# Reordering the final rows' sums of squares, scaling and stores at the end of the last down-projection group

A Trainium2 kernel in Tile, reviewed for correctness before it was run.

## The reference

~~~python
import math
import jax, jax.numpy as jnp
from jax import lax
import numpy as np
D_MODEL = 1024
BATCH = 1
SEQ = 512
DEPTH = 1
CHUNK = 64
EPS = 1e-6
A_HEADS = 8
A_DK = 128
A_DV = 256
CONV_W = 4
B_HEADS = 4
B_DK = 256
B_DV = 512
ROPE_BASE = 10000.0
D_FF = 4 * D_MODEL
A_QK = A_HEADS * A_DK
A_V = A_HEADS * A_DV
B_QK = B_HEADS * B_DK
B_V = B_HEADS * B_DV
IN_SIZES = (A_QK, A_QK, A_V, A_V, A_HEADS, A_HEADS, B_QK, B_QK, B_V, B_V, D_MODEL, D_MODEL)
D_IN = sum(IN_SIZES)
kernel_name = "hybrid_gdn_retention_sandwich_block"
def rmsnorm(x, w):
    xf = x.astype(jnp.float32)
    y = xf * lax.rsqrt(jnp.mean(xf * xf, axis=-1, keepdims=True) + EPS)
    return (y * w.astype(jnp.float32)).astype(x.dtype)
def l2norm(x):
    xf = x.astype(jnp.float32)
    return (xf * lax.rsqrt(jnp.sum(xf * xf, axis=-1, keepdims=True) + EPS)).astype(x.dtype)
def _split_cols(t, sizes):
    out, start = [], 0
    for s in sizes:
        out.append(t[..., start:start + s])
        start += s
    return out
def causal_depthwise_conv(x, w):
    k_taps, s = w.shape[0], x.shape[1]
    xp = jnp.pad(x, ((0, 0), (k_taps - 1, 0), (0, 0)))
    y = xp[:, 0:s] * w[0]
    for j in range(1, k_taps):
        y = y + xp[:, j:j + s] * w[j]
    return y
def rotary(t, positions):
    d = t.shape[-1]
    inv_freq = ROPE_BASE ** (-jnp.arange(0, d, 2, dtype=jnp.float32) / d)
    ang = positions.astype(jnp.float32)[:, None] * inv_freq[None, :]
    cos = jnp.cos(ang)[None, :, None, :]
    sin = jnp.sin(ang)[None, :, None, :]
    t1, t2 = t[..., :d // 2], t[..., d // 2:]
    return jnp.concatenate([t1 * cos - t2 * sin, t1 * sin + t2 * cos], axis=-1).astype(t.dtype)
def to_chunks(t):
    b, s, h = t.shape[:3]
    t = t.reshape(b, s // CHUNK, CHUNK, h, *t.shape[3:])
    return jnp.moveaxis(t, 3, 1)
def from_chunks(t):
    t = jnp.moveaxis(t, 1, 3)
    return t.reshape(t.shape[0], t.shape[1] * t.shape[2], *t.shape[3:])
def chunk_gated_delta_rule(q, k, v, beta, g):
    dtype = v.dtype
    q, k, v = (to_chunks(t.astype(jnp.float32)) for t in (q, k, v))
    beta, g = (to_chunks(t.astype(jnp.float32)) for t in (beta, g))
    g_cum = jnp.cumsum(g, axis=-1)
    idx = jnp.arange(CHUNK)
    causal = idx[:, None] >= idx[None, :]
    strict = idx[:, None] > idx[None, :]
    decay = jnp.exp(jnp.where(causal, g_cum[..., :, None] - g_cum[..., None, :], -jnp.inf))
    k_beta = k * beta[..., None]
    lower = jnp.where(strict, jnp.einsum('bhncd,bhnmd->bhncm', k_beta, k) * decay, 0.0)
    eye = jnp.broadcast_to(jnp.eye(CHUNK, dtype=jnp.float32), lower.shape)
    t_inv = lax.linalg.triangular_solve(lower, eye, left_side=True, lower=True, unit_diagonal=True)
    u = jnp.einsum('bhncm,bhnme->bhnce', t_inv, v * beta[..., None])
    w = jnp.einsum('bhncm,bhnmd->bhncd', t_inv, k_beta * jnp.exp(g_cum)[..., None])
    attn = jnp.where(causal, jnp.einsum('bhncd,bhnmd->bhncm', q, k) * decay, 0.0)
    q_exp = q * jnp.exp(g_cum)[..., None]
    g_last = g_cum[..., -1:]
    k_dec = k * jnp.exp(g_last - g_cum)[..., None]
    last_dec = jnp.exp(g_last[..., 0])
    def step(state, inp):
        qe, ww, uu, aqk, kd, ld = inp
        v_new = uu - jnp.einsum('bhck,bhkv->bhcv', ww, state)
        o = jnp.einsum('bhck,bhkv->bhcv', qe, state) + jnp.einsum('bhcm,bhmv->bhcv', aqk, v_new)
        state = state * ld[..., None, None] + jnp.einsum('bhck,bhcv->bhkv', kd, v_new)
        return state, o
    b, h = q.shape[0], q.shape[1]
    state0 = jnp.zeros((b, h, q.shape[-1], v.shape[-1]), jnp.float32)
    xs = tuple(jnp.moveaxis(t, 2, 0) for t in (q_exp, w, u, attn, k_dec, last_dec))
    _, o = lax.scan(step, state0, xs)
    return from_chunks(jnp.moveaxis(o, 0, 2)).astype(dtype)
def chunk_retention(q, k, v):
    dtype = v.dtype
    q, k, v = (to_chunks(t.astype(jnp.float32)) for t in (q, k, v))
    h = q.shape[1]
    log_gamma = jnp.log1p(-jnp.exp2(-5.0 - jnp.arange(h, dtype=jnp.float32)))
    pos = jnp.arange(CHUNK, dtype=jnp.float32)
    dist = jnp.abs(pos[:, None] - pos[None, :])
    intra = jnp.exp(log_gamma[:, None, None] * dist)
    scores = jnp.einsum('bhncd,bhnmd->bhncm', q, k) * intra[None, :, None]
    o_intra = jnp.einsum('bhncm,bhnme->bhnce', scores, v)
    q_dec = jnp.exp(log_gamma[:, None] * (pos + 1.0))[None, :, :, None]
    k_dec = jnp.exp(log_gamma[:, None] * (CHUNK - 1.0 - pos))[None, :, :, None]
    chunk_dec = jnp.exp(log_gamma * CHUNK)[None, :, None, None]
    def step(state, inp):
        qc, kc, vc = inp
        o = jnp.einsum('bhcd,bhde->bhce', qc * q_dec, state)
        state = state * chunk_dec + jnp.einsum('bhcd,bhce->bhde', kc * k_dec, vc)
        return state, o
    state0 = jnp.zeros((q.shape[0], h, q.shape[-1], v.shape[-1]), jnp.float32)
    xs = tuple(jnp.moveaxis(t, 2, 0) for t in (q, k, v))
    _, o_inter = lax.scan(step, state0, xs)
    o = o_intra + jnp.moveaxis(o_inter, 0, 2)
    return from_chunks(o).astype(dtype)
def hybrid_layer(x, n_mix_pre, n_mix_post, n_mlp_pre, n_mlp_post, w_in, conv_a, a_log, dt_bias,
                 norm_a, norm_b, w_br_a, w_br_b, w_out, w_up, w_down):
    b, s, _ = x.shape
    xn = rmsnorm(x, n_mix_pre)
    proj = xn @ w_in
    qa, ka, va, za, beta_logit, a_dt, qb, kb, vb, gb, gate_a, gate_b = _split_cols(proj, IN_SIZES)
    qkv = jax.nn.silu(causal_depthwise_conv(jnp.concatenate([qa, ka, va], axis=-1), conv_a))
    qa, ka, va = _split_cols(qkv, (A_QK, A_QK, A_V))
    qa = l2norm(qa.reshape(b, s, A_HEADS, A_DK)) * (A_DK ** -0.5)
    ka = l2norm(ka.reshape(b, s, A_HEADS, A_DK))
    va = va.reshape(b, s, A_HEADS, A_DV)
    beta = jax.nn.sigmoid(beta_logit)
    g = -jnp.exp(a_log) * jax.nn.softplus(a_dt + dt_bias)
    oa = chunk_gated_delta_rule(qa, ka, va, beta, g)
    oa = rmsnorm(oa, norm_a) * jax.nn.silu(za.reshape(b, s, A_HEADS, A_DV))
    ya = oa.reshape(b, s, A_V) @ w_br_a
    positions = jnp.arange(s)
    qb = rotary(qb.reshape(b, s, B_HEADS, B_DK), positions)
    kb = rotary(kb.reshape(b, s, B_HEADS, B_DK), positions) * (B_DK ** -0.5)
    vb = vb.reshape(b, s, B_HEADS, B_DV)
    ob = chunk_retention(qb, kb, vb)
    ob = rmsnorm(ob, norm_b.reshape(B_HEADS, B_DV)) * jax.nn.silu(gb.reshape(b, s, B_HEADS, B_DV))
    yb = ob.reshape(b, s, B_V) @ w_br_b
    mix = (jax.nn.sigmoid(gate_a) * ya + jax.nn.sigmoid(gate_b) * yb) @ w_out
    x = x + rmsnorm(mix, n_mix_post)
    hn = rmsnorm(x, n_mlp_pre)
    ff = jnp.square(jax.nn.relu(hn @ w_up)) @ w_down
    return x + rmsnorm(ff, n_mlp_post)
def setup_inputs(seed: int = 0) -> dict:
    key = jax.random.key(seed)
    ks = jax.random.split(key, 16)
    L = DEPTH
    def nrm(k, shape, fan_in):
        return jax.random.normal(k, shape, jnp.float32) * fan_in ** -0.5
    def gain(k, shape):
        return 1.0 + 0.05 * jax.random.normal(k, shape, jnp.float32)
    x = jax.random.normal(ks[0], (BATCH, SEQ, D_MODEL), jnp.float32)
    dt = jnp.exp(jax.random.uniform(ks[8], (L, A_HEADS), jnp.float32,
                                    minval=math.log(1e-3), maxval=math.log(1e-1)))
    dt_bias = dt + jnp.log(-jnp.expm1(-dt))
    a_log = jnp.log(jax.random.uniform(ks[9], (L, A_HEADS), jnp.float32, minval=1.0, maxval=16.0))
    return {
        "x": x,
        "norm_mix_pre": gain(ks[1], (L, D_MODEL)),
        "norm_mix_post": gain(ks[2], (L, D_MODEL)),
        "norm_mlp_pre": gain(ks[3], (L, D_MODEL)),
        "norm_mlp_post": gain(ks[4], (L, D_MODEL)),
        "w_in": nrm(ks[5], (L, D_MODEL, D_IN), D_MODEL),
        "conv_a": nrm(ks[6], (L, CONV_W, 2 * A_QK + A_V), CONV_W),
        "a_log": a_log,
        "dt_bias": dt_bias,
        "norm_a": gain(ks[7], (L, A_DV)),
        "norm_b": gain(ks[10], (L, B_V)),
        "w_br_a": nrm(ks[11], (L, A_V, D_MODEL), A_V),
        "w_br_b": nrm(ks[12], (L, B_V, D_MODEL), B_V),
        "w_out": nrm(ks[13], (L, D_MODEL, D_MODEL), D_MODEL),
        "w_up": nrm(ks[14], (L, D_MODEL, D_FF), D_MODEL),
        "w_down": nrm(ks[15], (L, D_FF, D_MODEL), D_FF),
    }
def reference(x, norm_mix_pre, norm_mix_post, norm_mlp_pre, norm_mlp_post, w_in, conv_a, a_log,
              dt_bias, norm_a, norm_b, w_br_a, w_br_b, w_out, w_up, w_down):
    for l in range(DEPTH):
        x = hybrid_layer(x, norm_mix_pre[l], norm_mix_post[l], norm_mlp_pre[l], norm_mlp_post[l],
                         w_in[l], conv_a[l], a_log[l], dt_bias[l], norm_a[l], norm_b[l],
                         w_br_a[l], w_br_b[l], w_out[l], w_up[l], w_down[l])
    return x
_drawn_inputs = setup_inputs
def setup_inputs(seed=0):
    import zlib
    import numpy as np
    out = dict(_drawn_inputs(seed))
    spreads = {}
    factors = {}
    for name, (base, spread) in spreads.items():
        noise = np.random.default_rng([zlib.crc32(name.encode()), seed]).standard_normal(out[name].shape)
        drawn = base * np.exp(spread * noise) if base else spread * noise
        out[name] = __import__('jax').numpy.asarray(drawn.astype(out[name].dtype))
    for name, factor in factors.items():
        out[name] = (out[name] * factor).astype(out[name].dtype)
    return out
~~~

## The kernel before

This version passed the check below.

Parts that the change does not touch are left out, as marked.

~~~python
import itertools
from contextlib import ExitStack
import numpy as np
import concourse.bass as bass
import concourse.tile as tile
from concourse import mybir
from concourse._compat import with_exitstack
F32 = mybir.dt.float32
F32R = mybir.dt.float32r
I32 = mybir.dt.int32
BF16 = mybir.dt.bfloat16
AF = mybir.ActivationFunctionType
ALU = mybir.AluOpType
PSUM = bass.MemoryType.PSUM
DRAM = bass.MemoryType.DRAM
P = 128
T = 512
D = 1024
EPS = 1e-6
OFF_QA, OFF_KA, OFF_VA, OFF_ZA = 0, 1024, 2048, 4096
OFF_BA = 6144
OFF_QB, OFF_KB, OFF_VB, OFF_GB = 6160, 7184, 8208, 10256
OFF_GA, OFF_GBR = 12304, 13328
JOBS_FROM, JOB_US = 70.0, 8.5
SMALL_US, CONV_US, TOK_US, PK_US, INV_US, DB_US = 10.5, 6.5, 2.5, 2.0, 46, 1.2
VT_US, KS_US, PX_US, PC_US, GATE_US, FEAT_US, INV_PRIO, CONV_PRIO, SMALL_PRIO, KEY_PRIO, DECAY_US, AHEAD, TR_US, REC_PRIO, OUT_PRIO, SUM_PRIO = 2.5, 2.4, 3.5, 2.4, 11.0, 1.0, 0, 600, 800, 600, 20.0, 700, 2.2, 900, 900, 300
DFF = 4096
REST = 860.0, 985.0
# ... lines 29 to 52 left out
def hybrid_block_kernel(ctx: ExitStack, tc: tile.TileContext, a: dict, out: bass.AP):
# ... lines 54 to 58 left out
    cp = ctx.enter_context(tc.tile_pool(name="cp", bufs=1))
    ring = ctx.enter_context(tc.tile_pool(name="ring", bufs=3))
# ... lines 61 to 66 left out
    act = ctx.enter_context(tc.tile_pool(name="act", bufs=2))
    sm = ctx.enter_context(tc.tile_pool(name="sm", bufs=2))
    psm = ctx.enter_context(tc.tile_pool(name="psm", bufs=4, space=PSUM))
    psx = ctx.enter_context(tc.tile_pool(name="psx", bufs=4, space=PSUM))
    dr = ctx.enter_context(tc.tile_pool(name="dr", bufs=2, space=DRAM))
# ... lines 72 to 81 left out
    def weights(src, k0, nk, c0, ncols, keep=None, paced=True):
# ... lines 83 to 85 left out
        raw = pool.tile([P, 1024], F32, tag=tag, name="raw", bufs=2)
# ... lines 87 to 121 left out
    def split_weights(raw, n, nk, keep=None, ahead=200):
        if keep is None:
            hi = ring.tile([P, 1024], F32R, tag="whi", name="whi")
            lo = ring.tile([P, 1024], F32R, tag="wlo", name="wlo")
# ... lines 126 to 134 left out
    class BlockSums:
        def __init__(self, src, c1, c2, tag, full=True):
# ... lines 137 to 140 left out
            self.t = {i: dr.tile([P, 4, 512], F32, tag=f"{tag}{i}", name="sums", bufs=1) for i in self.made}
# ... lines 142 to 162 left out
    def block_raw(block):
        n = next(loads)
        pool, tag = raw_pools[n % len(raw_pools)]
        raw = pool.tile([P, 1024], F32, tag=tag, name="raw", bufs=2)
# ... lines 167 to 192 left out
    def bank(pool):
        if pool is psx:
            return [psx.tile([P, T], F32, tag="dl", name="dl", bufs=3) for _ in range(2)]
        return [psm.tile([P, T], F32, tag="mm", name="mm") for _ in range(2)]
# ... lines 197 to 273 left out
    def feature_major(src, xs, c0, ncols, kts, krow0=0, keeps=None, kept=None):
        nf = ncols // P
        pss = [psm.tile([P, xs[0].shape[2]], F32, tag="mm", name="mm") for _ in range(nf)]
# ... lines 277 to 296 left out
    def token_major(src, lhs, c0, kts, krow0=0):
        pss = [psm.tile([P, T], F32, tag="mm", name="mm") for _ in range(4)]
# ... lines 299 to 314 left out
    def rsqrt(xv, n, name):
        yi = sm.tile([P, n], I32, tag=f"rs_i{n}", name="rs_i")
        y = sm.tile([P, n], F32, tag=f"rs_{name}", name="rs_y")
        t = sm.tile([P, n], F32, tag=f"rs_t{n}", name="rs_t")
# ... lines 319 to 328 left out
    cmat = cp.tile([P, 2 * P], F32, name="cmat")
    ident, tri = cmat[:, 0:P], cmat[:, P : 2 * P]
    ab = cp.tile([P, 16], F32, name="ab")
    ones = cp.tile([P, P], F32, name="ones")
    vecs = cp.tile([P, 18], F32, name="vecs")
    convw = cp.tile([P, P], F32, name="convw")
# ... lines 335 to 337 left out
    xs = [act.tile([P, 8, T], F32R, tag="actT", name="actT") for _ in range(2)]
    eg = cp.tile([P, 4, 8], F32, name="eg")
    neg_eg = cp.tile([P, 4, 8], F32, name="neg_eg")
    egl = cp.tile([P, 4, 8], F32, name="egl")
    beta = cp.tile([P, 4, 8], F32, name="beta")
    neg_g = cp.tile([P, 4, 8], F32, name="neg_g")
    def root_steps(v):
        y, t = (sm.tile([P, 1], F32, tag=n, name=n) for n in ("nr_y", "nr_t"))
# ... lines 346 to 350 left out
        )
    def root_of_minus_half(v, pin=lambda ins: ins):
        y, steps = root_steps(v)
        for step in steps:
            pin(step())
        return y
    def rows_to_features(xn, t, dst):
        tt = slice(t * P, (t + 1) * P)
        for half in range(2):
            ps = psx.tile([P, 4, P], F32, tag="dl", name="tr", bufs=3)
# ... lines 361 to 367 left out
    pf = forms.enter_context(tc.tile_pool(name="pf", bufs=1))
# ... lines 369 to 377 left out
    def two_halves(pool, name, tag, n, width):
        return Halves(n, [
            pf.tile([P, 2048], F32, tag=tag, name=name)[:, : n * width].rearrange("p (n w) -> p n w", n=n),
            pool.tile([P, n, width], F32, name=name),
        ])
    delta_rule = ExitStack()
    pa = delta_rule.enter_context(tc.tile_pool(name="pa", bufs=1))
# ... lines 385 to 387 left out
    rinv = pa.tile([P, 32], F32, name="rinv")
    br = pa.tile([P, 32], F32, name="br")
    brd = pa.tile([P, 32], F32, name="brd")
    for i in range(2):
        nc.gpsimd.memset(rt.tiles[i], 0.0)
    with tc.tile_pool(name="xp", bufs=2) as xp:
        warm = xp.tile([P, T], BF16, name="warm", bufs=1)
        nc.vector.memset(warm, 0.0)
        nc.vector.memset(ones, 1.0)
        first = xp.tile([1, 1], F32, name="first", bufs=1)
        nc.scalar.activation(first, ones[0:1, 0:1], AF.Sqrt)
        nc.scalar.dma_start(cmat[:, 0:P], a["c_mat"][:, 0:P])
        nrow = xp.tile([8, P], F32, name="nrow", bufs=1)
        nc.scalar.dma_start(nrow, a["norm_mix_pre"][0].rearrange("(k c) -> k c", c=P))
        pw = psm.tile([P, T], F32, tag="mm", name="warm")
# ... lines 403 to 405 left out
        k_acc = cp.tile([P, 4, D], F32R, tag="acc", name="keep")
        kept = [(k_acc[:, 2 * i, :], k_acc[:, 2 * i + 1, :]) for i in range(2)]
        for _ in range(2):
            w = act.tile([P, 2, D], F32R, tag="og", name="keep")
            kept.append((w[:, 0, :], w[:, 1, :]))
        xts, raws = [], []
        for pair in range(2):
            for t in (2 * pair, 2 * pair + 1):
                xt = xp.tile([P, D], F32, tag="x", name="x", bufs=4)
                nc.sync.dma_start(xt, x_d[t * P : (t + 1) * P, :])
                xts.append(xt)
            for j in (2 * pair, 2 * pair + 1):
                raw = xp.tile([P, 1024], F32, tag="kraw", name="kraw", bufs=4)
# ... lines 419 to 426 left out
        wf = xp.tile([P, 8], F32, name="wf", bufs=1)
        pv = psx.tile([P, 4, P], F32, tag="dl", name="tr", bufs=3)
# ... lines 429 to 431 left out
        def squares(t):
            v = xp.tile([P, 1], F32, tag="xv", name="xv")
            junk = xp.tile([P, D], BF16, tag="junk", name="junk")
# ... lines 435 to 439 left out
        def normed(t, y, engines):
            xn = xp.tile([P, D], F32, tag="xn", name="xn")
# ... lines 442 to 448 left out
        def banks(n):
            return [psx.tile([P, 2, 256], F32, tag="dl", name="tr", bufs=3) for _ in range(n)]
# ... lines 451 to 474 left out
        pss = banks(3) + [psx.tile([P, 2, 256], F32, tag="tr", name="tr", bufs=1)]
# ... lines 476 to 483 left out
        first_keys = [psm.tile([P, T], F32, tag="mm", name="mm") for _ in range(4)]
# ... lines 485 to 500 left out
        vecs_in = xp.tile([P, P], F32, name="vecs_in")
# ... lines 502 to 504 left out
        conv_in = xp.tile([P, P], F32, name="conv_in")
# ... lines 506 to 522 left out
        raw = ring.tile([P, 1024], F32, tag="raw", name="raw", bufs=2).rearrange("p (k c) -> p k c", k=8)
        nc.sync.dma_start(raw, w_in[:, OFF_BA : OFF_BA + P].rearrange("(k p) c -> p k c", p=P))
        next(loads)
        ba_w = ring.tile([P, 1024], F32R, tag="whi", name="whi").rearrange("p (k c) -> p k c", k=8)
# ... lines 527 to 549 left out
        pba = psx.tile([P, T], F32, tag="tr", name="pba", bufs=1)
# ... lines 551 to 562 left out
        pv = psx.tile([P, 4, P], F32, tag="dl", name="tr", bufs=3)
# ... lines 564 to 567 left out
    pa2 = delta_rule.enter_context(tc.tile_pool(name="pa2", bufs=1))
    class Clock:
# ... lines 570 to 594 left out
        def ready(self, wait):
            if isinstance(wait, str):
                return self.events.get(wait, float("inf"))
            return wait
        def step(self, item):
            try:
                w = next(item[1])
# ... lines 602 to 634 left out
    def product_features(src, xs, c0, ncols, kts, krow0, finish):
        nf = ncols // P
        pss = [psm.tile([P, T], F32, tag="mm", name="mm") for _ in range(nf)]
# ... lines 638 to 655 left out
    def product_tokens(src, c0, kts, finish):
        pss = [psm.tile([P, T], F32, tag="mm", name="mm") for _ in range(4)]
        for k0 in range(0, kts, 2):
            clock.vector(1.2)
            wh, wl = weights(src, k0, 2, c0, 512)
            for t in range(4):
                tt = slice(t * P, (t + 1) * P)
# ... lines 663 to 672 left out
    def token_bank():
        return psx.tile([P, 4, P], F32, tag="tr", name="tr", bufs=1)
    def chain_bank():
        return psx.tile([P, 4, P], F32, tag="dl", name="dl", bufs=3)
    scratch = pa2.tile([P, T + 16], F32, tag="vn", name="scratch")
    g_d = dr.tile([32, P], F32, tag="g", name="g_d", bufs=1)
# ... lines 679 to 681 left out
    def small_chain():
        baT = pa2.tile([32, T], F32, tag="st", name="baT")
# ... lines 684 to 693 left out
        with tc.high_priority(SMALL_PRIO):
# ... lines 695 to 706 left out
            ea = scratch[:, 256:264]
            tc.keep_in_program_order(nc.scalar.activation(ea, ab[:, 0:8], AF.Exp))
            nc.vector.scalar_tensor_tensor(um1, u, -1.0, e, ALU.add, ALU.subtract)
            nc.vector.reciprocal(u, u)
# ... lines 711 to 727 left out
        nc.scalar.copy(g_rows, pg[0:32, 2, :])
        nc.gpsimd.dma_start(g_d, g_rows)
        nc.vector.tensor_scalar(by_head(neg_g), sums, -1.0, None, ALU.mult)
        nc.scalar.activation(by_head(eg), sums, AF.Exp)
        nc.scalar.activation(by_head(egl), totals, AF.Exp)
        nc.vector.tensor_scalar(neg_eg, eg, -1.0, None, ALU.mult)
        for g4 in range(2):
            gb = pa2.tile([P, 16, P], F32, tag="vt", name="gb", bufs=2)
            rows = g_d[16 * g4 : 16 * g4 + 16].rearrange("n t -> (n t)")
            nc.gpsimd.dma_start(gb.rearrange("p n t -> p (n t)"), rows.partition_broadcast(P))
            nc.gpsimd.affine_select(
                gb, gb, pattern=[[0, 16], [1, P]], compare_op=ALU.is_ge, fill=-1e30, base=0, channel_multiplier=-1
            )
# ... lines 741 to 749 left out
    def gated_features(o_t, norms, tb=None):
        og = [act.tile([P, 4, T], F32R, tag="og", name="og") for _ in range(2)]
        for f in range(4):
            ps = psx.tile([P, 4, P], F32, tag="tr", name="tr", bufs=1)
# ... lines 754 to 760 left out
    class Rows2:
        def __init__(self, parts):
            self.parts = parts
        def __getitem__(self, key):
            p, t, cs = key
            return self.parts[t // 2][p, t % 2, cs]
    class Rows:
        def __init__(self, rows, feature):
            self.rows, self.feature = rows, feature
        def __call__(self, t):
            return self.rows(t)
    def conv_silu(ps, ch, y, th=None):
        def tap(j):
# ... lines 774 to 790 left out
    def sum_squares(pt, dst):
        for c in range(4):
            junk = sm.tile([P, 480], BF16, tag="junk", name="junk", bufs=1)[:, :P]
# ... lines 794 to 819 left out
    def ya_filler(g2):
        def make():
            og = ogs[g2]
            for half in range(2):
                ws = []
                for pair in range(2):
                    pss = [psm.tile([P, T], F32, tag="mm", name="mm") for _ in range(2)]
# ... lines 827 to 849 left out
    with delta_rule:
        mt = acc_tile = None
        ssks = [pa2.tile([P, 16], F32, name=f"ssk{g4}") for g4 in range(2)]
# ... lines 853 to 860 left out
        def keys_chain(g4):
# ... lines 862 to 878 left out
            for i in range(4):
                h = 4 * g4 + i
                pk = psx.tile([P, 4, P], F32, tag="dl", name="dl", bufs=3)
# ... lines 882 to 893 left out
        def base_inverse():
            yield "mt0"
            mrb = act.tile([P, 2, 1024], F32, tag="og", name="mrb")
            mb, rb = mrb[:, 0, :], mrb[:, 1, :]
            mb3 = mb.rearrange("p (c m) -> p m c", m=32)
            rb3 = rb.rearrange("p (c i) -> p c i", c=32)
            nc.gpsimd.memset(rb, 0.0)
            nc.gpsimd.memset(rb[:, 0:1024:33], 1.0)
            tmp = pa2.tile([P, 256], F32, tag="vn", name="tmp")
            rn = act.tile([P, 32, 64], F32, tag="og", name="rn")
# ... lines 904 to 906 left out
            with tc.high_priority(INV_PRIO):
# ... lines 908 to 913 left out
                nc.vector.transpose(mb.rearrange("p (c m) -> p c m", m=32), diag.rearrange("p n c -> p c n"))
                nc.gpsimd.memset(rn[:, :, 32:64], 0.0)
                for j in range(31):
                    nr, ni = 31 - j, j + 1
# ... lines 918 to 940 left out
        def double_blocks():
# ... lines 942 to 944 left out
            def bank(n):
                return psx.tile([P, T], F32, tag="dl", name="dl", bufs=3).rearrange("p (n c) -> p n c", n=n)
# ... lines 947 to 989 left out
        def value_chain(g2, f, pss):
# ... lines 991 to 993 left out
            yield clock.vector(2.1, 0.9) + CONV_US
            early = g2 < 2 and f % 2
            if not early:
                yield from clock.bank()
            pt = to_tokens(vt[:, f].rearrange("p c n -> p (c n)"), chain_bank if early else token_bank)
            if not early:
                clock.tr = clock.now + TR_US
            n = 4 * (h0 + f // 2)
# ... lines 1002 to 1006 left out
        def query_chain(g2, pss):
            h0 = 2 * g2
            qf = qfs[g2] = pa2.tile([P, 2, T], F32, tag="qf", name="qf", bufs=3)
            ssq = pa2.tile([P, 8], F32, tag="ssq", name="ssq", bufs=3)
# ... lines 1011 to 1014 left out
            for hh in range(2):
# ... lines 1016 to 1019 left out
                pk = psx.tile([P, 4, P], F32, tag="dl", name="dl", bufs=3)
                for c in range(4):
                    cs = slice(c * P, (c + 1) * P)
                    clock.matmul(pk[:, c, :], kf[:, h, cs], qf[:, hh, cs], start=True, stop=True)
                at = dall[:, 4 * h : 4 * h + 4, :]
                with tc.high_priority(KEY_PRIO):
                    nc.vector.tensor_tensor(at, pk, at, ALU.mult)
                yield clock.vector(0.7, 0.2) + VT_US
            rq = rqs[g2] = pa2.tile([P, 8], F32, tag="rq", name="rq", bufs=3)
# ... lines 1029 to 1031 left out
        def value_filler(g2):
            def make():
                vts[g2] = pa2.tile([P, 4, 4, P], F32, tag="vt", name="vt", bufs=2)
# ... lines 1035 to 1050 left out
        def gate_filler(g2):
            def make():
                zz = zzs[g2] = pa2.tile([P, 4, T], F32, tag="zz", name="zz")
# ... lines 1054 to 1059 left out
        def late_gates_filler():
            z2 = zzs[2] = pa2.tile([P, 4, T], F32, tag="zz", name="zz")
            parts = pa2.tile([P, 2, T], F32, name="zz3"), pa2.tile([P, 2, T], F32, tag="qf", name="zz3", bufs=3)
# ... lines 1063 to 1083 left out
            def pair():
                return [psm.tile([P, T], F32, tag="mm", name="mm") for _ in range(2)]
# ... lines 1086 to 1124 left out
        def recurrence(g2):
            vt, qf, rq = vts[g2], qfs[g2], rqs[g2]
            h0 = 2 * g2
            sso = pa2.tile([P, 8], F32, tag="sso", name="sso")
            state = pa2.tile([P, 4, P], F32, tag="st", name="st")
            for c in range(4):
                cs = slice(c * P, (c + 1) * P)
                nn = [4 * (h0 + hh) + c for hh in range(2)]
                vx = vt[:, :, c, :]
                hs = [slice(0, 2), slice(2, 4)]
                if c:
                    ks = chain_bank()
                    for hh in range(2):
                        clock.matmul(ks[:, hs[hh], :], kf[:, h0 + hh, cs], state[:, hs[hh], :], start=True, stop=True)
                    with tc.high_priority(REC_PRIO):
                        for hh in range(2):
                            nc.vector.scalar_tensor_tensor(
                                vx[:, hs[hh], :], ks[:, hs[hh], :], neg_eg[:, c, h0 + hh : h0 + hh + 1], vx[:, hs[hh], :],
                                ALU.mult, ALU.add,
                            )
                    t1 = clock.now
                    qs = chain_bank()
                    for hh in range(2):
                        clock.matmul(qs[:, hs[hh], :], qf[:, hh, cs], state[:, hs[hh], :], start=True, stop=True)
                    yield KS_US - (clock.now - t1)
                px = chain_bank()
                for hh in range(2):
                    clock.matmul(px[:, hs[hh], :], rt[:, nn[hh], :], vx[:, hs[hh], :], start=True, stop=True)
                vn = pa2.tile([P, 4, P], F32, tag="vn", name="vn")
                with tc.high_priority(REC_PRIO):
                    for w, scale in ((vx, brd), (vn, br))[c == 3 :]:
                        for hh in range(2):
                            nc.scalar.activation(w[:, hs[hh], :], px[:, hs[hh], :], AF.Copy, scale=scale[:, nn[hh] : nn[hh] + 1])
                yield PX_US
                if c < 3:
                    pc = chain_bank()
                    for hh in range(2):
                        clock.matmul(pc[:, hs[hh], :], kd[:, 3 * (h0 + hh) + c, :], vx[:, hs[hh], :], start=True, stop=True)
                    with tc.high_priority(REC_PRIO):
                        if c:
                            for hh in range(2):
                                nc.vector.scalar_tensor_tensor(
                                    state[:, hs[hh], :], state[:, hs[hh], :], egl[:, c, h0 + hh : h0 + hh + 1], pc[:, hs[hh], :],
                                    ALU.mult, ALU.add,
                                )
# ... lines 1170 to 1172 left out
                if c:
                    with tc.high_priority(OUT_PRIO):
                        for hh in range(2):
                            nc.scalar.activation(
                                vx[:, hs[hh], :], qs[:, hs[hh], :], AF.Copy, scale=eg[:, c, h0 + hh : h0 + hh + 1]
                            )
                po = chain_bank()
                for hh in range(2):
                    clock.matmul(po[:, hs[hh], :], dall[:, nn[hh], :], vn[:, hs[hh], :], start=True, stop=True)
                with tc.high_priority(OUT_PRIO):
                    if c:
# ... lines 1184 to 1186 left out
                for hh in range(2):
                    junk = sm.tile([P, 480], BF16, tag="junk", name="junk", bufs=1)[:, :256].rearrange("p (a n) -> p a n", a=2)
                    nc.scalar.activation(
                        junk, vx[:, hs[hh], :], AF.Square, accum_out=sso[:, 4 * hh + c : 4 * hh + c + 1]
                    )
                yield PC_US - (clock.now - t1)
            v = pa2.tile([P, 8], F32, tag="ov", name="ov")
# ... lines 1194 to 1196 left out
            rstd = pa2.tile([P, 8], F32, tag="rstd", name="rstd", bufs=2)
            nc.vector.tensor_tensor(rstd, rsqrt(v, 8, "o"), rq, ALU.mult)
            rows_of[g2] = rstd
        def gate_chain(g2):
# ... lines 1201 to 1213 left out
            og = ogs[g2] = [act.tile([P, 4, T], F32R, tag="og", name="og") for _ in range(2)]
# ... lines 1215 to 1230 left out
        def feature_sums():
            x = pf.tile([P, 2, 4, 256], F32, tag="f3", name="full")
            y = pf.tile([P, 2, 4, 256], F32, tag="f2", name="full")
            z = pa2.tile([P, 2, T], F32, tag="qf", name="full", bufs=3)
            def form(i):
                return pf.tile([P, 2, 4, 256], F32R, tag=f"f{(0, 1, 3, 2)[i]}", name="xsum")
# ... lines 1237 to 1249 left out
        def first_keys_filler():
            ths = pa2.tile([P, 4, T], F32, tag="zz", name="th")
# ... lines 1252 to 1257 left out
        def second_keys_filler():
            ths = act.tile([P, 4, T], F32, tag="og", name="th")
# ... lines 1260 to 1266 left out
        clock.start(small_chain())
        for step in first_keys_filler():
            while any(clock.ready(c[0]) <= clock.now for c in clock.chains):
                clock.step(next(c for c in clock.chains if clock.ready(c[0]) <= clock.now))
        acc = cp.tile([P, 8, T], F32, tag="acc", name="acc")
        mt = acc.rearrange("p k t -> p (k t)").rearrange("p (n c) -> p n c", c=P)
# ... lines 1273 to 1299 left out
    with tc.tile_pool(name="pb", bufs=1) as pb_:
        rope = pb_.tile([P, 2, T], F32, name="rope")
# ... lines 1302 to 1304 left out
        ya_d = dr.tile([P, 4, D], F32, tag="ya", name="ya_d", bufs=1)
        def tmp(name):
            return pb_.tile([P, T], F32, tag="tm", name=name, bufs=8)
# ... lines 1308 to 1333 left out
        def scores(h, rows):
            dec = pb_.tile([P, T], F32, tag="dec", name="dec", bufs=2)
            nc.scalar.dma_start(dec, a["c_decay"][h])
            pss = feature_major(w_in, xs, OFF_QB + h * 256, 256, 8)
            og = features(h - 1, rows) if rows else None
            qs, ks = (pb_.tile([P, 2, 2, T], F32R, tag=nm, name=nm) for nm in ("qr", "kr"))
            qs, ks = [qs[:, 0], qs[:, 1]], [ks[:, 0], ks[:, 1]]
# ... lines 1341 to 1345 left out
            sall = pb_.tile([P, 2560], F32R, tag="s", name="s")
            done = 0
            for i in range(4):
                t0 = min(i * P, 256)
                n = T - t0
                ps = psx.tile([P, T], F32, tag="dl", name="dl", bufs=3)
# ... lines 1352 to 1368 left out
            return scs, og
        def features(h, rows):
            return gated_features(rows, lambda f: nb[:, 4 * h + f : 4 * h + f + 1])
        def outputs(h, scs):
            vs = [pb_.tile([P, 4, T], F32R, tag=f"vr{i}", name="vr") for i in range(2)]
            gs = pb_.tile([P, 4, T], F32, tag="kr", name="gs")
# ... lines 1375 to 1380 left out
            o = pb_.tile([P, 4, T], F32, tag="qr", name="o")
            ss = pb_.tile([P, 4], F32, tag="oss", name="oss")
            for j in range(4):
                ps = psx.tile([P, T], F32, tag="dl", name="dl", bufs=3)
# ... lines 1385 to 1395 left out
            v = pb_.tile([P, 4], F32, tag="ov", name="ov")
            nc.vector.tensor_scalar(v, ss, 1.0 / 512, EPS, ALU.mult, ALU.add)
            rstd = rsqrt(v, 4, "b")
            for t in range(4):
                nc.scalar.mul(o[:, t, :], o[:, t, :], rstd[:, t : t + 1])
            return Rows(None, lambda t, f: o[:, t, f * P : (f + 1) * P])
        def gate_unit(sums, off, gated):
# ... lines 1403 to 1410 left out
            seven(w_in, off, off + 512, sums, token_product(quarters), tmp, out)
        rows = None
        for h in range(4):
            scs, og = scores(h, rows)
            if h == 0:
                def gate_a(t, half, src):
# ... lines 1417 to 1424 left out
            else:
                for half, pss in branch_partial(w_br[1], og, 4 * (h - 1)):
                    for t in range(4):
# ... lines 1428 to 1430 left out
                        else:
                            nc.vector.tensor_tensor(dst, dst, pss[t], ALU.add)
            rows = outputs(h, scs)
        og = features(3, rows)
        ya, gates = [], []
        for i in range(2):
            ya.append(pb_.tile([P, 2, D], F32, tag=f"vr{i}", name="ya"))
            kept = nc.scalar.dma_start(ya[i], ya_d[:, 2 * i : 2 * i + 2, :])
            gates.append(pb_.tile([P, 2, D], F32, tag=("qr", "kr")[i], name="tb"))
        def gate_b(t, half, src):
            hs = slice(half * 512, half * 512 + 512)
            tb = gates[t // 2][:, t % 2, hs]
            nc.scalar.activation(tb, src, AF.Tanh, scale=0.5)
            if t < 2:
                return
            m = acc_rows(t, half)
            nc.vector.scalar_tensor_tensor(m, tb, 1.0, m, ALU.add, ALU.mult)
            nc.vector.tensor_tensor(m, m, ya[t // 2][:, t % 2, hs], ALU.add)
        gate_unit(gb_sums, OFF_GBR, gate_b)
        kept = []
        for i in (1, 0, 3, 2):
            if i != 2:
                w = pf.tile([P, 2, D], F32R, tag=f"f{i}", name="keep")
            else:
                w = pb_.tile([P, 2560], F32R, tag="s", name="keep")[:, 0:2048].rearrange("p (a c) -> p a c", a=2)
            kept.append(weights(w_br[1], 12 + len(kept), 1, 0, D, (w[:, 0, :], w[:, 1, :])))
        mix = [act.tile([P, 8, T], F32R, tag="actT", name="actT") for _ in range(2)]
        for pair in (1, 0):
            pss = [[psm.tile([P, T], F32, tag="mm", name="mm") for _ in range(2)] for _ in range(2)]
            for i in range(2):
                t = 2 * pair + i
                tt = slice(t * P, (t + 1) * P)
                for half in range(2):
                    hs = slice(half * 512, half * 512 + 512)
                    for kt in range(4):
                        mm3(
                            pss[i][half], [o[:, kt, tt] for o in og], [w[:, 0, hs] for w in kept[kt]], kt == 0, kt == 3
                        )
                    m = gates[pair][:, i, hs]
                    total = pss[i][half]
                    if t < 2:
                        rest, total = ya[t // 2][:, t % 2, hs], acc_rows(t, half)
                        nc.vector.tensor_tensor(total, total, pss[i][half], ALU.add)
                    else:
# ... lines 1475 to 1477 left out
                    ps = psx.tile([P, 4, P], F32, tag="dl", name="tr", bufs=3)
# ... lines 1479 to 1485 left out
    with tc.tile_pool(name="pm", bufs=1) as pm:
        rows_in = []
        def broadcast_row(vec, tag):
            w = pm.tile([P, D], F32, tag=tag, name=tag)
            rows_in.append(nc.gpsimd.dma_start(w, vec.partition_broadcast(P)))
            return w
        wpost = broadcast_row(a["norm_mix_post"][0], "post")
        wmlp = broadcast_row(a["norm_mlp_pre"][0], "wmlp")
        x2 = acc.rearrange("p k t -> p (k t)").rearrange("p (t d) -> p t d", t=4)
        hn = [pm.tile([P, 8, T], F32R, tag=f"hn{i}", name="hn") for i in range(2)]
        def row_tiles(src, lhs, krow0, keeps, done, order):
            kept = {}
            for tiles in order:
                pss = [[psm.tile([P, T], F32, tag="mm", name="mm") for _ in range(2)] for _ in tiles]
                def product(i, half, kt):
                    wh, wl = kept[kt]
                    hs = slice(half * 512, half * 512 + 512)
                    mm3(pss[i][half], lhs(kt, tiles[i]), (wh[:, 0, hs], wl[:, 0, hs]), kt == 0, kt == 7)
                if len(tiles) == 2:
                    for kt in range(8):
# ... lines 1506 to 1515 left out
                for i, t in enumerate(tiles):
                    done(t, pss[i])
        hss = [slice(half * 512, half * 512 + 512) for half in range(2)]
        def norm_halves(parts):
            ss = sm.tile([P, 2], F32, tag="nh_s", name="nh_s")
            v = sm.tile([P, 2], F32, tag="nh_v", name="nh_v")
            for half, (p, then) in enumerate(parts):
                junk = pm.tile([P, 512], BF16, tag="junk", name="junk")
# ... lines 1524 to 1526 left out
            nc.vector.scalar_tensor_tensor(v[:, 1:2], ss[:, 1:2], -0.5 / D, v[:, 0:1], ALU.mult, ALU.add)
            return root_of_minus_half(v[:, 1:2])
        def add_normed(t, parts, w, order=(0, 1)):
            fw = pm.tile([P, D], F32, tag="ym", name="fw", bufs=4)
            def weigh(i):
                half = order[i]
                nc.vector.tensor_tensor(fw[:, hss[half]], parts[half], w[:, hss[half]], ALU.mult)
            y = norm_halves([(parts[half], weigh) for half in order])
            for half in range(2):
                x = x2[:, t, hss[half]]
                nc.vector.scalar_tensor_tensor(x, fw[:, hss[half]], y, x, ALU.mult, ALU.add)
            return fw
        for t in range(4):
            residual = nc.gpsimd.dma_start(x2[:, t, :], x_d[t * P : (t + 1) * P, :])
        def halves(w):
            w = w.rearrange("p k t -> p (k t)")
            return w[:, 0:1024], w[:, 1024:2048]
        def og_keeps():
            return [halves(act.tile([P, 4, T], F32R, tag="og", name="keep")) for _ in range(2)]
        def four_keeps(pool, tag):
            w = pool.tile([P, 4, D], F32R, tag=tag, name="keep")
            return [(w[:, 2 * i, :], w[:, 2 * i + 1, :]) for i in range(2)]
        def s4_keep():
            return [halves(pm.tile([P, 4, T], F32R, tag="s4", name="keep"))]
        def mix_done(t, ps):
            xn = add_normed(t, ps, wpost)
            y = norm_halves([(x2[:, t, hs], lambda half: None) for hs in hss])
            for half in range(2):
                hs = hss[half]
                nc.vector.scalar_tensor_tensor(xn[:, hs], x2[:, t, hs], y, wmlp[:, hs], ALU.mult, ALU.mult)
            rows_to_features(xn, t, hn)
        keeps = [None] * 3 + og_keeps() + s4_keep() + four_keeps(pm, "r4")
# ... lines 1559 to 1576 left out
        class Squares:
            def __init__(self, grp):
                self.r = pm.tile([P, 2, 2, 4, 256], F32, tag="r4", name="r4")
                og = [act.tile([P, 2, 4, 256], F32R, tag="og", name="ffq") for _ in range(2)]
                a2 = act.tile([P, 2, 2, 4, 256], F32R, tag="actT", name="ffq")
# ... lines 1582 to 1587 left out
                s23 = act.tile([P, 2, 2, 4, 256], F32R, tag="actT", name="ffq")
                s4 = pm.tile([P, 2, 4, 256], F32R, tag="s4", name="ffq")
# ... lines 1590 to 1617 left out
        def seven_down(grp, x):
            src = w_down[grp * D : (grp + 1) * D, :]
            plain, summed = block_products(src, down_sums[grp], token_product(x))
            def add(th, ch, parts, op=ALU.add, new=False, prio=400):
                with tc.high_priority(prio):
                    for t in range(2):
                        dst = facc[:, 2 * th + t, hss[ch]]
                        if not new or grp:
                            nc.vector.tensor_tensor(dst, dst, parts[t], op)
                        elif op is ALU.add:
                            nc.scalar.copy(dst, parts[t])
                        else:
                            nc.scalar.mul(dst, parts[t], -1.0)
            a = bank(psx)
            plain(a, "11", 0, 0, True)
# ... lines 1633 to 1643 left out
            def s3():
                summed(a, "s3", 3, False)
                add(1, 1, a, ALU.subtract)
            for step in (s1, s2) if grp == 3 else (s2, s1, s3):
                step()
            plain(c, "s4", 1, 512, False)
            add(0, 1, c, prio=0)
            if grp < 3:
                summed(a, "22", 4, False)
                add(1, 0, a, new=True)
                return
            early = []
            for t in range(2):
                rows = Finish(t)
                for half in range(2):
                    rows.columns(512 * half, 512)
                rows.y = root_of_minus_half(rows.v[:, 1:2])
                early.append(rows)
            ws = {}
            for name, i in (("s3", 3), ("22", 4)):
                kept = pm.tile([P, 8, T], F32R, tag=f"hn{i // 4}", name="keep").rearrange("p k t -> p (k t)")
# ... lines 1665 to 1667 left out
            r, q = [Finish(2 + t) for t in range(2)]
            full, cols = slice(0, 512), (slice(0, 256), slice(256, 512))
            def last(t, c, pss, name, first):
                for ks in range(2):
                    wts = [w[:, :, c] for w in ws[name, ks]]
                    token_product(x, (t,))(pss, name, ks, wts, first)
            def add(t, c, ps, half, op=ALU.add):
                dst = facc[:, 2 + t, hss[half]][:, c]
                return nc.vector.tensor_tensor(dst, dst, ps[:, c], op)
            pin = tc.keep_in_program_order
            last(0, full, a, "s3", False)
            with tc.high_priority(400):
# ... lines 1680 to 1682 left out
            d = psm.tile([P, T], F32, tag="mm", name="mm")
            last(0, full, (d, None), "22", True)
            pin(add(0, full, d, 0))
            early[0].store_sums()
            pin(r.square(0, 512))
            pin(r.weigh(0, 512))
            pin(r.mean())
            r.y = root_of_minus_half(r.v[:, 1:2], pin)
            early[1].store_sums()
            last(1, full, a, "s3", False)
            pin(add(1, full, a[1], 1, ALU.subtract))
            pin(add(1, cols[1], a[1], 0))
            pin(q.square(512, 512))
            r.store(512, 512, nc.sync, pin)
            pin(q.weigh(512, 512))
            pin(q.mean())
            e = psm.tile([P, T], F32, tag="mm", name="mm")
            last(1, cols[1], (None, e[:, cols[1]]), "22", True)
            last(1, cols[0], (None, a[1][:, cols[0]]), "22", False)
            pin(add(1, cols[1], e, 0))
            pin(q.square(256, 256))
            pin(q.weigh(256, 256))
            pin(q.mean())
            r.store(0, 512, nc.sync, pin)
            pin(add(1, cols[0], a[1], 0))
            pin(q.square(0, 256))
            pin(q.weigh(0, 256))
            pin(q.mean())
            q.y = root_of_minus_half(q.v[:, 2:3], pin)
            for c0, n, eng in ((512, 512, nc.scalar), (256, 256, nc.sync), (0, 256, nc.scalar)):
                q.store(c0, n, eng, pin)
        class Finish:
            def __init__(self, t):
                self.t, self.fw = t, pm.tile([P, D], F32, tag="ym", name="fw", bufs=4)
                self.ss, self.v = (pm.tile([P, 3], F32, tag=n, name=n, bufs=4) for n in ("fi_s", "fi_v"))
                self.done, self.rows = 0, out[0, t * P : (t + 1) * P, :]
            def square(self, c0, n):
                junk = pm.tile([P, 512], BF16, tag="junk", name="junk")
                f, s = facc[:, self.t, c0 : c0 + n], self.ss[:, self.done : self.done + 1]
                return nc.scalar.activation(junk[:, :n], f, AF.Square, accum_out=s)
            def weigh(self, c0, n):
                cs = slice(c0, c0 + n)
                return nc.vector.tensor_tensor(self.fw[:, cs], facc[:, self.t, cs], wpost[:, cs], ALU.mult)
            def mean(self):
                i, v = self.done, self.v
                s, self.done = self.ss[:, i : i + 1], i + 1
# ... lines 1729 to 1732 left out
                return nc.vector.tensor_scalar(v[:, 0:1], s, -0.5 / D, -0.5 * EPS, ALU.mult, ALU.add)
            def columns(self, c0, n):
                self.square(c0, n)
                self.weigh(c0, n)
                self.mean()
            def store_sums(self):
                for hs in hss:
                    fw = self.fw[:, hs]
                    tc.keep_in_program_order(nc.scalar.mul(fw, fw, self.y))
                    nc.gpsimd.dma_start(self.rows[:, hs], fw, accum_op=ALU.add)
            def store(self, c0, n, eng, pin):
                cs = slice(c0, c0 + n)
                x = x2[:, self.t, cs]
                pin(nc.vector.scalar_tensor_tensor(x, self.fw[:, cs], self.y, x, ALU.mult, ALU.add))
                eng.dma_start(self.rows[:, cs], x)
        up_keeps, kept = four_keeps(pm, "facc") + four_keeps(act, "actT"), {}
        for grp in range(4):
# ... lines 1750 to 1757 left out
            if not grp:
                facc = pm.tile([P, 4, D], F32, tag="facc", name="facc")
# ... lines 1760 to 1766 left out
            if grp == 2:
                for t in range(2):
                    with tc.issue_after(latest[0].ins):
                        nc.sync.dma_start(out[0, t * P : (t + 1) * P, :], x2[:, t, :])
            seven_down(grp, sq.dst)
_INS = [
# ... lines 1773 to 1775 left out
def kernel(**inputs):
# ... lines 1777 to 1782 left out
    for name, v in given.items():
        arrays[f"in_{name}_dram"] = v
        aps[name] = nc.dram_tensor(
            f"in_{name}_dram", v.shape, mybir.dt.from_np(v.dtype), kind="ExternalInput"
        ).ap()
    out = nc.dram_tensor("out_0_dram", (1, T, D), F32, kind="ExternalOutput").ap()
# ... lines 1789 to 1793 left out
~~~

## The change

The change shortens the tail of the kernel, where the last group's down-projection is normalised, added to the residual and stored. The accumulating stores of the first two row tiles are split into single halves, so that ScalarE can interleave them with the squares of the third tile, and the third tile's stores are issued earlier. For the fourth tile both remaining column adds and squares run before the weighing and mean steps. The last weigh is slipped between the steps of the final inverse root.

~~~diff
--- before.py
+++ after.py
@@ -1682,34 +1682,39 @@
             r.columns(512, 512)
             d = psm.tile([P, T], F32, tag="mm", name="mm")
             last(0, full, (d, None), "22", True)
             pin(add(0, full, d, 0))
-            early[0].store_sums()
+            early[0].store_sum(0)
             pin(r.square(0, 512))
             pin(r.weigh(0, 512))
             pin(r.mean())
             r.y = root_of_minus_half(r.v[:, 1:2], pin)
-            early[1].store_sums()
+            early[0].store_sum(512)
+            r.store(512, 512, nc.sync, pin)
             last(1, full, a, "s3", False)
             pin(add(1, full, a[1], 1, ALU.subtract))
             pin(add(1, cols[1], a[1], 0))
             pin(q.square(512, 512))
-            r.store(512, 512, nc.sync, pin)
+            for c0 in (0, 512):
+                early[1].store_sum(c0)
+            r.store(0, 512, nc.sync, pin)
             pin(q.weigh(512, 512))
             pin(q.mean())
             e = psm.tile([P, T], F32, tag="mm", name="mm")
             last(1, cols[1], (None, e[:, cols[1]]), "22", True)
             last(1, cols[0], (None, a[1][:, cols[0]]), "22", False)
             pin(add(1, cols[1], e, 0))
             pin(q.square(256, 256))
+            pin(add(1, cols[0], a[1], 0))
+            pin(q.square(0, 256))
             pin(q.weigh(256, 256))
             pin(q.mean())
-            r.store(0, 512, nc.sync, pin)
-            pin(add(1, cols[0], a[1], 0))
-            pin(q.square(0, 256))
+            pin(q.mean())
+            q.y, steps = root_steps(q.v[:, 2:3])
+            pin(steps[0]())
             pin(q.weigh(0, 256))
-            pin(q.mean())
-            q.y = root_of_minus_half(q.v[:, 2:3], pin)
+            for step in steps[1:]:
+                pin(step())
             for c0, n, eng in ((512, 512, nc.scalar), (256, 256, nc.sync), (0, 256, nc.scalar)):
                 q.store(c0, n, eng, pin)
         class Finish:
             def __init__(self, t):
@@ -1734,13 +1739,13 @@
             def columns(self, c0, n):
                 self.square(c0, n)
                 self.weigh(c0, n)
                 self.mean()
-            def store_sums(self):
-                for hs in hss:
-                    fw = self.fw[:, hs]
-                    tc.keep_in_program_order(nc.scalar.mul(fw, fw, self.y))
-                    nc.gpsimd.dma_start(self.rows[:, hs], fw, accum_op=ALU.add)
+            def store_sum(self, c0):
+                cs = slice(c0, c0 + 512)
+                fw = self.fw[:, cs]
+                tc.keep_in_program_order(nc.scalar.mul(fw, fw, self.y))
+                nc.gpsimd.dma_start(self.rows[:, cs], fw, accum_op=ALU.add)
             def store(self, c0, n, eng, pin):
                 cs = slice(c0, c0 + n)
                 x = x2[:, self.t, cs]
                 pin(nc.vector.scalar_tensor_tensor(x, self.fw[:, cs], self.y, x, ALU.mult, ALU.add))
~~~

## The check

The check is the build for the chip, then a run in the instruction-level simulator with its race detector on. The run must end, and the outputs must be finite and agree with the reference within bounds. The ways it can end:

A. it passes
B. a data race: two accesses to the same memory (SBUF, PSUM or DRAM) that nothing orders, a PSUM bank conflict among them
C. a semaphore race: a wait that different increments can meet, or an increment or clear that is not ordered with a wait and can change what the wait sees
D. deadlock or hang: instructions wait on each other for ever, whether the build finds the cycle, the simulator stops, or the run times out
E. NaN or inf turns up in an output or on the way
F. wrong values: finite, but they differ from the reference by more than the check allows
G. a read of memory that was never written or still holds another tile's data, or an access out of bounds
H. the build refuses the kernel: no space, an operand or instruction that the hardware rules do not allow, or a check of the builder such as low-precision accumulation
I. the chip stops the program with an error

## The review, before the run

**Least trusted place: the partial sums of `q`.** `Finish` picks its sum column through a counter.

- `square` sends its accumulator output to `self.ss[:, self.done : self.done + 1]`.
- Only `mean` advances the counter, by `s, self.done = self.ss[:, i : i + 1], i + 1`.
- Each `square` must therefore be followed by its `mean` before the next `square` is traced. `columns` and the old tail keep that alternation, and the diff leaves both methods as they were.

Tracing `q` through the new tail:
1. `q.square(512, 512)`: done = 0, writes `ss[:, 0:1]`.
2. `q.mean()`: reads column 0, done becomes 1.
3. `q.square(256, 256)`: writes `ss[:, 1:2]`.
4. `q.square(0, 256)`: done is still 1, so it writes `ss[:, 1:2]` again.
5. `q.mean()`: reads column 1, done becomes 2.
6. `q.mean()`: reads `ss[:, 2:3]`, which nothing has written.

Column 1 loses the sum of columns 256 to 511, and column 2 is read without a writer. The `ss` tile is `[P, 3]` with tag `fi_s` and `bufs=4`, and there are exactly four `Finish` objects, so no earlier `Finish` filled that slot.

The tile belongs to `pm`, which opens after `pb_` has closed and probably lies over bytes of earlier pools. The simulator would then refuse the read because the bytes still belong to an earlier tile. If they were never written they hold NaN. Dependency tracking cannot repair this, because there is no producer to wait for.

**Second suspicion: slots of `nr_y`.** `sm` has two buffers, and the tail makes four roots: early[0], early[1], r, q.
- r's root needs early[0]'s slot, yet `early[0].store_sum(512)`, which still reads `early[0].y`, is now traced after r's root.
- The slot is freed by that ScalarE multiply. It depends on `early[0].fw` and `early[0].y`, not on `r.y`.
- If the pin orders instructions per engine, ScalarE runs `r.square(0, 512)` and then the multiply, while VectorE waits for the slot. There is no cycle.
- If the pin is one order across engines, this is a build-time deadlock. The definition is not shown, and per-engine order is the likelier reading.
- q's root reuses early[1]'s slot after both of its `store_sum` calls, so it is safe.

**Checked and found safe**
- `store_sum(0)` and `store_sum(512)` on both early tiles cover the same two halves as the old loop over `hss`. The accumulating DMAs still target disjoint columns.
- Their base rows are written by the `grp == 2` store to `out`, unchanged.
- `r.store(512, 512, ...)` moves earlier, but `r.columns(512, 512)` has weighed those columns and `r.y` is complete. `r.store(0, 512, ...)` follows `r.weigh(0, 512)`.
- `r` needs two sums and alternates correctly: `columns`, then square, weigh, mean. Its root reads `v[:, 1:2]`.
- `add(1, cols[0], a[1], 0)` still follows the product into `a[1][:, cols[0]]`. It also follows the earlier reads of `a[1]`, which the tracked PSUM dependencies cover. No bank is added.
- `root_steps` returns the pair `y, steps`, as `root_of_minus_half` already unpacks it. Splitting the steps around `q.weigh(0, 256)` keeps their order.
- `q.weigh(0, 256)` precedes the q stores, and the three stores cover columns 0 to 1023 once.
- No explicit semaphore is touched.

The defect is fixed at trace time and does not depend on timing. Shapes and dtypes are legal, so the build would let it through unless it checks for reads without a writer. Giving each `square` its own column index, separate from the `mean` counter, would cure it.

Chances: A 2%, B 1%, C 1%, D 8%, E 9%, F 4%, G 73%, H 2%, I 0%.

Forecast: G

## The result

The version deadlocked.

~~~text
DeadlockException: Deadlock detected!
Tile nr_y_11068 (needed by I-11070, InstActivation from kernel.py::347) is waiting for a slot of tag 'nr_y' (without tag= or offset=, a tile's tag is its name) of pool 'sm' (bufs=2); all of that tag's slots are held by nr_y_10983, nr_y_11000.
If the tiles on a line above must be live at the same time, raise bufs= for their tag or give some of them another tag.
  line 1794, in kernel: with tile.TileContext(nc) as tc:
~~~

## The repair

A later version passed the same check. Against the failing version:

~~~diff
--- before.py
+++ after.py
@@ -335,28 +335,28 @@
     na, nb = vecs[:, 0:2], vecs[:, 2:18]
     def transpose(ps, src):
         nc.tensor.transpose(ps, src, ident)
     xs = [act.tile([P, 8, T], F32R, tag="actT", name="actT") for _ in range(2)]
     eg = cp.tile([P, 4, 8], F32, name="eg")
     neg_eg = cp.tile([P, 4, 8], F32, name="neg_eg")
     egl = cp.tile([P, 4, 8], F32, name="egl")
     beta = cp.tile([P, 4, 8], F32, name="beta")
     neg_g = cp.tile([P, 4, 8], F32, name="neg_g")
-    def root_steps(v):
-        y, t = (sm.tile([P, 1], F32, tag=n, name=n) for n in ("nr_y", "nr_t"))
+    def root_steps(v, pool=None):
+        y, t = ((pool or sm).tile([P, 1], F32, tag=n, name=n, bufs=4 if pool else 2) for n in ("nr_y", "nr_t"))
         return y, (
             lambda: nc.scalar.activation(y, v, AF.Sqrt, scale=-2.0),
             lambda: nc.vector.reciprocal(y, y),
             lambda: nc.vector.scalar_tensor_tensor(t, y, y, v, ALU.mult, ALU.mult),
             lambda: nc.vector.scalar_tensor_tensor(y, t, 1.5, y, ALU.add, ALU.mult),
         )
-    def root_of_minus_half(v, pin=lambda ins: ins):
-        y, steps = root_steps(v)
+    def root_of_minus_half(v, pin=lambda ins: ins, pool=None):
+        y, steps = root_steps(v, pool)
         for step in steps:
             pin(step())
         return y
     def rows_to_features(xn, t, dst):
         tt = slice(t * P, (t + 1) * P)
         for half in range(2):
             ps = psx.tile([P, 4, P], F32, tag="dl", name="tr", bufs=3)
             for kk in range(4):
                 k = half * 4 + kk
@@ -1651,19 +1651,19 @@
             if grp < 3:
                 summed(a, "22", 4, False)
                 add(1, 0, a, new=True)
                 return
             early = []
             for t in range(2):
                 rows = Finish(t)
                 for half in range(2):
                     rows.columns(512 * half, 512)
-                rows.y = root_of_minus_half(rows.v[:, 1:2])
+                rows.y = root_of_minus_half(rows.v[:, 1:2], pool=pm)
                 early.append(rows)
             ws = {}
             for name, i in (("s3", 3), ("22", 4)):
                 kept = pm.tile([P, 8, T], F32R, tag=f"hn{i // 4}", name="keep").rearrange("p k t -> p (k t)")
                 for ks in range(2):
                     hi, lo = (kept[:, 1024 * h : 1024 * h + 1024] for h in (2 * ks, 2 * ks + 1))
                     ws[name, ks] = split_weights(down_sums[3].raw(i, ks), 1024, 2, (hi, lo))
             r, q = [Finish(2 + t) for t in range(2)]
             full, cols = slice(0, 512), (slice(0, 256), slice(256, 512))
@@ -1681,19 +1681,19 @@
                 add(0, full, a[0], 0)
             r.columns(512, 512)
             d = psm.tile([P, T], F32, tag="mm", name="mm")
             last(0, full, (d, None), "22", True)
             pin(add(0, full, d, 0))
             early[0].store_sum(0)
             pin(r.square(0, 512))
             pin(r.weigh(0, 512))
             pin(r.mean())
-            r.y = root_of_minus_half(r.v[:, 1:2], pin)
+            r.y = root_of_minus_half(r.v[:, 1:2], pin, pm)
             early[0].store_sum(512)
             r.store(512, 512, nc.sync, pin)
             last(1, full, a, "s3", False)
             pin(add(1, full, a[1], 1, ALU.subtract))
             pin(add(1, cols[1], a[1], 0))
             pin(q.square(512, 512))
             for c0 in (0, 512):
                 early[1].store_sum(c0)
             r.store(0, 512, nc.sync, pin)
@@ -1703,33 +1703,34 @@
             last(1, cols[1], (None, e[:, cols[1]]), "22", True)
             last(1, cols[0], (None, a[1][:, cols[0]]), "22", False)
             pin(add(1, cols[1], e, 0))
             pin(q.square(256, 256))
             pin(add(1, cols[0], a[1], 0))
             pin(q.square(0, 256))
             pin(q.weigh(256, 256))
             pin(q.mean())
             pin(q.mean())
-            q.y, steps = root_steps(q.v[:, 2:3])
+            q.y, steps = root_steps(q.v[:, 2:3], pm)
             pin(steps[0]())
             pin(q.weigh(0, 256))
             for step in steps[1:]:
                 pin(step())
             for c0, n, eng in ((512, 512, nc.scalar), (256, 256, nc.sync), (0, 256, nc.scalar)):
                 q.store(c0, n, eng, pin)
         class Finish:
             def __init__(self, t):
                 self.t, self.fw = t, pm.tile([P, D], F32, tag="ym", name="fw", bufs=4)
                 self.ss, self.v = (pm.tile([P, 3], F32, tag=n, name=n, bufs=4) for n in ("fi_s", "fi_v"))
-                self.done, self.rows = 0, out[0, t * P : (t + 1) * P, :]
+                self.done, self.squared, self.rows = 0, 0, out[0, t * P : (t + 1) * P, :]
             def square(self, c0, n):
                 junk = pm.tile([P, 512], BF16, tag="junk", name="junk")
-                f, s = facc[:, self.t, c0 : c0 + n], self.ss[:, self.done : self.done + 1]
+                f, s = facc[:, self.t, c0 : c0 + n], self.ss[:, self.squared : self.squared + 1]
+                self.squared += 1
                 return nc.scalar.activation(junk[:, :n], f, AF.Square, accum_out=s)
             def weigh(self, c0, n):
                 cs = slice(c0, c0 + n)
                 return nc.vector.tensor_tensor(self.fw[:, cs], facc[:, self.t, cs], wpost[:, cs], ALU.mult)
             def mean(self):
                 i, v = self.done, self.v
                 s, self.done = self.ss[:, i : i + 1], i + 1
                 if i:
                     return nc.vector.scalar_tensor_tensor(
~~~

## Which parts matter

Each of these was run through the same check:

- only the part of the repair at lines 344 to 345 (from `def root_steps(v):`) of the failing version: deadlocked, as before
- only the part of the repair at lines 1723 to 1726 (from `self.done, self.rows = 0, out[0, t * P : (t + 1) * P, :]`) of the failing version: deadlocked, as before
- the repair without its part at lines 1660 to 1660 (from `rows.y = root_of_minus_half(rows.v[:, 1:2])`) of the failing version: passed the check
- the repair without its part at lines 1690 to 1690 (from `r.y = root_of_minus_half(r.v[:, 1:2], pin)`) of the failing version: passed the check
- the repair without its part at lines 1712 to 1712 (from `q.y, steps = root_steps(q.v[:, 2:3])`) of the failing version: passed the check
- the repair without its part at lines 1723 to 1726 (from `self.done, self.rows = 0, out[0, t * P : (t + 1) * P, :]`) of the failing version: read memory that it had not written, or went out of bounds ("RuntimeError: Attempt to read data for sbuf tensor fi_s_11028 (id: 1337) accessed memory that's potentially conflicting with /   - ya_7620 (line 1437, id: 911)")

## Why

**What runs out of slots.** `root_steps` takes `nr_y` from pool `sm`, which has two buffers. The message names `nr_y_10983` and `nr_y_11000` as holders. Their ids differ by 17, and the code between two early roots creates exactly 17 items:
- `nr_y`, `nr_t` and four steps make 6.
- The three tiles of the next `Finish` make 3.
- Two `columns` calls, each with `junk`, square, weigh and mean, make 8.

So the holders are `early[0].y` and `early[1].y`. Tiles of a tag are first written in code order, and the next `nr_y` is r's. The waiter `nr_y_11068` is therefore `r.y`. Its first writer is I-11070, at line 347: `nc.scalar.activation(y, v, AF.Sqrt, scale=-2.0)`.

**Code order after the change:**
1. The early roots take both slots.
2. `early[0].store_sum(0)` reads `early[0].y`.
3. `pin(r.square(0, 512))`, the weigh and the mean follow.
4. r's root needs a slot. Its Sqrt is on ScalarE and pinned.
5. `early[0].store_sum(512)` is the last reader of `early[0].y`. It is a pinned `nc.scalar.mul`.
6. Both `early[1].store_sum(c0)` calls come later still, with the same pinned `nc.scalar.mul`.

Step 4 waits for a slot that only step 5 or step 6 can free. `keep_in_program_order` holds those ScalarE instructions behind the Sqrt, so the wait is a cycle. Before the change, `early[0].store_sums()` stood whole before r's root, and `early[1].store_sums()` before q's. Two slots sufficed.

**The repair.** The optional pool argument of `root_steps` and `root_of_minus_half` is only plumbing. The part at 344 to 345 alone still deadlocked, since no caller passes a pool. The three call sites move roots to `pm` with four buffers. Each of 1660, 1690 and 1712 can be dropped singly and the check passes, so none of them is needed by itself. By reading, either moving `r.y` or moving the early roots ends the cycle, while moving only `q.y` would not, since `r.y` would still be third for two slots. None of these single moves was run. More slots is a cure, because the pinned order really needs three of these tiles alive at once.

**A second fault.** The `squared` counter at 1723 to 1726 has nothing to do with the deadlock; alone it deadlocked as before. Without it, the otherwise repaired kernel was refused on reading `fi_s_11028`, over bytes of `ya_7620`. Two `q.square` calls now precede two `q.mean` calls. While `square` indexed by `self.done`, both wrote column 1, and the last mean read the unwritten column 2. The counter cures that. The deadlock hid it, because slots are settled when the kernel is built.

The smallest part of this repair that should suffice, by reading, is the plumbing, line 1690 and the counter (not run). A third `nr_y` buffer in `sm` in place of the first two should also do (not run). The evidence does not settle whether the pin orders per engine or across engines: either gives this cycle.

## On a chip

The deadlock is in Tile's slot scheduling and stops the build, so by the tool message no program reaches a chip. The second fault would do harm there: by the code, the last mean of `q` would take stale bytes as a sum and spoil the scale of the last row tile; this was not run on a chip.

## The review in hindsight

The review forecast G from the `square`/`mean` counter. That fault is real: the run without the `squared` part was refused on `fi_s`, over an earlier tile's bytes, as the review predicted. It was not the first failure, however.

The deadlock was in its second suspicion, with the right tag, the right two slots and the right late reader. The step that went wrong is "If the pin orders instructions per engine, ScalarE runs `r.square(0, 512)` and then the multiply, while VectorE waits for the slot. There is no cycle." It assumed that VectorE is the first writer of `y`. The steps of `root_steps` were left out above, so the review could not read that the first one is a ScalarE Sqrt.

Some printed lines pointed that way. `nc.scalar.activation(first, ones[0:1, 0:1], AF.Sqrt)` runs a Sqrt on ScalarE at the start. The diff places the VectorE op `q.weigh(0, 256)` right after `steps[0]`, which gains most if that step runs on another engine. The old order also finished each early tile's reads before the root that needed its slot. With the engine unknown, 8% for D was low: a ScalarE first step closes the cycle under either reading of the pin.

## What to carry to other kernels

When a change moves the last read of a tile later, list the tiles of its tag in code order and count how many must be alive when the next one is first written. If that count, the new tile included, exceeds the tag's buffers, and the next write is pinned ahead of every read that could free a slot, the scheduler cannot get out: add slots or finish the reads first. Find the engine of the first write before ruling a cycle out. A build-time deadlock can hide a later fault: here the slot repair without the separate square counter still read unwritten bytes.
